# A change to a kernel

A Trainium2 kernel in raw Bass. Each change is traced through the code before it is run; then its result is given, and at the end why.

## The inputs

From the reference program:

~~~python
D_MODEL = 1024
BATCH = 1
SEQ = 2048
DEPTH = 1
GRID_W = 64
CTX_LEN = 256
N_BRANCH = 4
BR_W = D_MODEL // 4
HEAD_DIM = 64
N_HEADS = BR_W // HEAD_DIM
CHUNK = 128
NA_ROWS = 8
NA_COLS = 16
LORA_W = 64
LORA_A = 64
RW_IN = 3 * BR_W + LORA_W + LORA_A
POOL_WINDOWS = (2, 4, 8, 16)
EPS = 1e-6
GN_EPS = 64e-5
IN_COLS = 10 * BR_W + RW_IN + N_BRANCH * D_MODEL
SEGMENTS = (("gm_u", BR_W), ("gm_v", BR_W), ("gm_g", BR_W),
            ("na_q", BR_W), ("na_k", BR_W), ("na_v", BR_W), ("na_g", BR_W),
            ("rw_in", RW_IN), ("rw_g", BR_W),
            ("pl_p", BR_W), ("pl_g", BR_W),
            ("merge", N_BRANCH * D_MODEL))
kernel_name = "hybrid_gmlp_natten_rwkv7_pool_dit"
_drawn_inputs = setup_inputs
def setup_inputs(seed: int = 0) -> dict:
    key = jax.random.key(seed)
    ks = jax.random.split(key, 32)
    f32 = jnp.float32
    def nrm(k, shape, s):
        return jax.random.normal(k, shape, f32) * s
    L, D, H, N = DEPTH, D_MODEL, N_HEADS, HEAD_DIM
    return {
        "x": nrm(ks[0], (BATCH, SEQ, D), 1.0),
        "c": nrm(ks[1], (BATCH, D), 1.0),
        "ctx": nrm(ks[2], (BATCH, CTX_LEN, D), 1.0),
        "c_ctx": nrm(ks[3], (D,), 1.0),
        "ada_w": nrm(ks[4], (L, D, 3 * D), 0.5 * D ** -0.5),
        "ada_b": nrm(ks[5], (L, 3 * D), 0.02),
        "norm_g": 1.0 + nrm(ks[6], (L, D), 0.05),
        "w_in": nrm(ks[7], (L, D, IN_COLS), D ** -0.5),
        "gm_ln_g": 1.0 + nrm(ks[8], (L, H, N), 0.05),
        "gm_ln_b": nrm(ks[9], (L, H, N), 0.02),
        "gm_ws": nrm(ks[10], (L, H, CHUNK, CHUNK), CHUNK ** -0.5),
        "gm_bs": 1.0 + nrm(ks[11], (L, H, CHUNK), 0.05),
        "na_rpb": nrm(ks[12], (L, H, 2 * NA_ROWS - 1, 2 * NA_COLS - 1), 0.1),
        "rw_mu": jax.random.uniform(ks[13], (L, RW_IN), f32, 0.0, 1.0),
        "rw_w0": jax.random.uniform(ks[14], (L, 2, BR_W), f32, -6.0, -1.0),
        "rw_w2": nrm(ks[15], (L, 2, LORA_W, BR_W), 0.1),
        "rw_a0": nrm(ks[16], (L, 2, BR_W), 0.1),
        "rw_a2": nrm(ks[17], (L, 2, LORA_A, BR_W), 0.1),
        "rw_kk": 0.85 + nrm(ks[18], (L, BR_W), 0.05),
        "rw_ka": 1.0 + nrm(ks[19], (L, BR_W), 0.05),
        "rw_rk": nrm(ks[20], (L, H, N), 0.1),
        "rw_gn_g": 1.0 + nrm(ks[21], (L, BR_W), 0.05),
        "rw_gn_b": nrm(ks[22], (L, BR_W), 0.02),
        "pl_w": nrm(ks[23], (L, H, N, N), N ** -0.5),
        "pl_scale": 1.0 + nrm(ks[24], (L, BR_W), 0.1),
        "w_br": nrm(ks[25], (L, N_BRANCH, BR_W, D), BR_W ** -0.5),
        "w_out": nrm(ks[26], (L, D, D), D ** -0.5),
        "final_g": 1.0 + nrm(ks[27], (D,), 0.05),
    }
def setup_inputs(seed=0):
    import zlib
    import numpy as np
    out = dict(_drawn_inputs(seed))
    spreads = {}
    factors = {'ctx': 3.475,
     'c_ctx': 2.74,
     'ada_b': 3.502,
     'norm_g': 3.258,
     'gm_ln_g': 22.473,
     'gm_ln_b': 50.59,
     'gm_bs': 21.47,
     'na_rpb': 200.0,
     'rw_w2': 6.31,
     'rw_a0': 8.0,
     'rw_kk': 199.707,
     'rw_ka': 4.63,
     'rw_gn_g': 51.897,
     'rw_gn_b': 200.0,
     'pl_scale': 16.559}
    for name, (base, spread) in spreads.items():
        noise = np.random.default_rng([zlib.crc32(name.encode()), seed]).standard_normal(out[name].shape)
        drawn = base * np.exp(spread * noise) if base else spread * noise
        out[name] = __import__('jax').numpy.asarray(drawn.astype(out[name].dtype))
    for name, factor in factors.items():
        out[name] = (out[name] * factor).astype(out[name].dtype)
    return out
~~~

## The kernel

This version passes the check below. Parts that the changes do not touch are left out, as marked.

~~~python
import numpy as np
import concourse.bass as bass
from concourse import mybir
from contextlib import ExitStack
F32 = mybir.dt.float32
F32R = mybir.dt.float32r
ALU = mybir.AluOpType
ACT = mybir.ActivationFunctionType
AX = mybir.AxisListType
P = 128
D = 1024
KT = D // P
CTX = 256
SEQ = 2048
NT = CTX + SEQ
BLK = 512
NB = SEQ // BLK
BR = 256
CH = 64
# ... lines 20 to 22 left out
Z_CTX, Z_LAT = 1, CTX + 2
# ... lines 24 to 28 left out
    return nc.Fori(first, end, engines=bass.OrderedEngineSet([eng.engine]), hint_back_edge=True)
# ... lines 30 to 41 left out
def front_stage(nc, t, s):
# ... lines 43 to 51 left out
    with ExitStack() as ctx:
        sb = lambda name, shape, dt=F32: ctx.enter_context(nc.sbuf_tensor(name, shape, dt))
# ... lines 54 to 72 left out
        ps = ctx.enter_context(nc.psum_tensor("proj_ps", [P, 8, BLK], F32))
# ... lines 74 to 92 left out
        V, A, T, G = nc.vector, nc.scalar, nc.tensor, nc.gpsimd
# ... lines 94 to 102 left out
        def _(sp):
            def load_raw(q, at):
                k = slice(0, 4) if q in (A11, A21) else slice(4, 8)
                sp.dma_start(raw[:, q, :, :], w_cols[:, k, bass.ds(at + (P if q in (A21, A22) else 0), P)]).then_inc(raw_in[q], 16)
# ... lines 107 to 109 left out
            def store(q, col, half, n, gates):
                at = (half * 2 + (1 if q in (Z22, Z12) else 0)) * BLK
                to = t["gatesT"][:, :, at:at + BLK] if gates else t["zT"][:, :, Z_LAT + at:Z_LAT + at + BLK]
                to = to[(1 if q in (Z21, Z22) else 0):, :, :][bass.ds(col, 1), :, :]
                sp.dma_start(to.rearrange("a p t -> p (a t)"), zs[:, q, :]).then_inc(stored[q], 16)
            def turn_of(half, n, col, after, c=None, gates=None, rows=None):
# ... lines 116 to 127 left out
                def ctx_out(i):
                    if c is not None:
                        sp.wait_ge(c_ev, c * 2 + (i + 1))
                        sp.dma_start(t["zT"][bass.ds(col + i, 1), :, Z_CTX:Z_CTX + CTX].rearrange("a p t -> p (a t)"), zc[:, i, :]).then_inc(c_stored[i], 16)
# ... lines 132 to 149 left out
            def later_rows(n):
                sp.wait_ge(turned, n + NX)
                sp.dma_start(late, x_rows[:, bass.ds(n + NX, 1), :].rearrange("p a d -> p (a d)")).then_inc(row_in, 16)
# ... lines 153 to 156 left out
            def single(half, after):
# ... lines 158 to 163 left out
                sp.sem_inc(stored[Z21], 16)
                sp.sem_inc(stored[Z22], 16)
# ... lines 166 to 215 left out
        def _(pool):
            G.memset(s["ones"][:], 1.0).then_inc(ones_ready, 1)
# ... lines 218 to 221 left out
        def _(act):
# ... lines 223 to 238 left out
            def copy_turned(m):
                act.wait_ge(turned, m + 1)
                A.copy(st[:, 4:8, m * P:(m + 1) * P], ps[:, 5 if m % 2 == 0 else 3, :].rearrange("p (k t) -> p k t", k=4)).then_inc(copied_a, 1)
# ... lines 242 to 246 left out
            def split_w(turn, i):
# ... lines 248 to 254 left out
                A.copy(wh[:, i, :, :], raw[:, q, :, :]).then_inc(w_hi, 1)
            def split_h(half, o):
# ... lines 257 to 262 left out
                A.copy(hh[:, o, :, :], h_of(half, o)).then_inc(h_hi, 1)
# ... lines 264 to 267 left out
            def ctx_out(turn, c, i):
# ... lines 269 to 271 left out
                A.copy(zc[:, i, :], ps[:, 3 + i, 0:CTX]).then_inc(c_ev, 1)
# ... lines 273 to 286 left out
            A.copy(rows, ps[:, 0, :]).then_inc(rows_set, 1)
# ... lines 288 to 341 left out
            for i in range(2):
                A.copy(ch[:, i, :, :], craw[:, 4 * i:4 * i + 4, :]).then_inc(c_hi, 1)
# ... lines 344 to 346 left out
            A.copy(ch[:, 2, :, :], craw[:, 0:4, :]).then_inc(c_hi, 1)
# ... lines 348 to 370 left out
        def _(dve):
# ... lines 372 to 404 left out
            def evict(turn, n):
                q = {2: Z11, 4: Z22, 5: Z21, 6: Z12}.get(n)
                to = part[:, {0: 0, 1: 1, 3: 2}[n], :] if q is None else zs[:, q, :]
# ... lines 408 to 412 left out
                if n in (0, 2):
                    V.tensor_copy(to, ps[:, 0, :]).then_inc(ev, 1)
# ... lines 415 to 417 left out
                V.tensor_tensor(to, ps[:, BANK[n], :], part[:, {1: 0, 3: 0, 4: 2, 5: 0, 6: 1}[n], :], ALU.add).then_inc(ev, 1)
# ... lines 419 to 704 left out
class Results:
# ... lines 706 to 711 left out
    def done(self, ins, result):
        assert self.names[self.n % self.each] == result, (self.names[self.n % self.each], result)
        self.n += 1
        ins.then_inc(self.sem, 1)
    def after(self, eng, turn, result):
        eng.wait_ge(self.sem, turn * self.each + self.at[result])
    def earlier(self, eng, turn, result):
        if not isinstance(turn, int) or turn > 0:
            self.after(eng, turn - 1, result)
    def own(self, eng, turn, ins, result):
        self.done(ins, result)
        self.after(eng, turn, result)
class Turns:
    def __init__(self, ctx, nc, name, results, each=None, first=0, leaves_out=((), ())):
        self.sem = ctx.enter_context(nc.semaphore(name))
        self.each, self.first = each or len(results), first
        self.at = {r: n + 1 for n, r in enumerate(results)}
        assert len(self.at) == len(results) <= self.each
        self.made = [[r for r in results if r not in leaves_out[d]] for d in range(2)]
        self.adds, self.n = [], [0, 0]
        for d in range(2):
            ends = [self.at[r] - 1 for r in self.made[d][1:]] + [self.each + self.at[self.made[1 - d][0]] - 1]
            self.adds.append({r: e - self.at[r] + 1 for r, e in zip(self.made[d], ends)})
    def done(self, ins, d, *results):
        for result in results:
            want = self.made[d][self.n[d] % len(self.made[d])]
            assert want == result, (want, result)
            self.n[d] += 1
        ins.then_inc(self.sem, sum(self.adds[d][result] for result in results))
    def after(self, eng, unit, result, back=0):
        k = (self.first - back) * self.each + self.at[result]
        if isinstance(unit, tuple):
            n, d = unit
            eng.wait_ge(self.sem, n * (2 * self.each) + (d * self.each + k))
        else:
            eng.wait_ge(self.sem, unit + (k - self.each))
    def own(self, eng, unit, ins, result):
        self.done(ins, unit[1], result)
        self.after(eng, unit, result)
NC_ALL = NT // CH
RB = 256
LEVELS = (1, 2, 4, 8, 16, 32)
DECAY = -float(np.exp(-0.5))
def recurrence_local_stage(nc, t, s, chain):
    with ExitStack() as ctx:
        sb = lambda name, shape, dt=F32: ctx.enter_context(nc.sbuf_tensor(name, shape, dt))
        sem = lambda name: ctx.enter_context(nc.semaphore(name))
        zin, zf, nbr = sb("z_halo", [P, 7, RB + 2]), sb("z_mixed", [P, 7, RB]), sb("neighbours", [P, 7, RB])
        th = sb("tanh_w_lo", [CH, RB])
        kkr, ksq, kk, rrk, kds = (sb(n, [P, 2, RB]) for n in ("kk_raw", "kk_sq", "kk_unit", "r_rk", "kd_sum"))
        lw, aa, uu, L, Lx = (sb(n, [P, 2, RB]) for n in ("log_w", "a_tanh", "k_rate", "log_run", "log_before"))
        inc = lw
        EP = sb("e_padded", [P, 2, 2, RB // CH, CH + 1])
        EN, kka, kd = sb("e_neg", [P, 2, RB]), sb("kk_a", [P, 2, RB]), sb("k_d", [P, 2, 2, RB])
        nx, ny, nt, rx = sb("kk_norm_sq", [P, 8]), sb("kk_norm_inv", [P, 8]), sb("kk_norm_step", [P, 8]), sb("kk_norm_rows", [P, 8, CH])
        AR, Rk = sb("a_r_hat", [P, 2, 2, RB]), sb("r_hat_kept", [P, 2, 2, RB])
        Bh, Kh = sb("b_hat", [P, 2, RB]), sb("k_hat", [P, 2, RB])
        Vt = sb("v_rows", [P, 2, 2 * P])
        Bt, Kt = sb("b_rows", [P, 2, 2 * P]), sb("k_rows", [P, 2, 2 * P])
# ... lines 771 to 776 stand in the diff
        lev0 = sb("level_0_turned", [P, 2, CH])
        tri = sb("chunk_masks", [P, 2, 2, CH])
        run1, i64, J = sb("scan_keep", [P, 2, RB]), sb("ident_64", [P, CH]), s["heads"]
        mu, omu, hmu = sb("mu", [P, 7]), sb("one_less_mu", [P, 7]), sb("half_mu", [P, 7])
        par = sb("rw_params", [P, 7, 2])
        hpar = sb("rw_half_params", [P, 4, 2])
        hka, oka = sb("half_ka", [P, 2]), sb("one_less_half_ka", [P, 2])
        lora, lora_of = sb("lora", [P, 2 * P]), sb("lora_both", [P, 2, 2 * P])
        pad = sb("rpb_padded", [4 * NDR, 2 * GRID - 1])
        pad_set, rpb_in, pad_out = sem("rpb_pad_set"), sem("rpb_in"), sem("rpb_pad_out")
        ps = ctx.enter_context(nc.psum_tensor("rw_ps", [P, 8, BLK], F32))
        consts_in, consts_set, masks = sem("rw_params_in"), Signal(ctx, nc, "rw_consts_set"), Signal(ctx, nc, "rw_masks")
        z_in, g_stored, y_stored, b_stored = sem("rw_z_in"), sem("g_stored"), sem("y_stored"), sem("bonus_stored")
        U = 64
# ... lines 791 to 793 left out
        prep_v = Turns(ctx, nc, "prep_vector", [f"mix{j}" for j in mixes] + ["ksq", "nx", "lw", "L", "Lx", "inc"] + newton + ["kka1", "rx", "kd"]
                       + ["kds", "bt", "R", "kk", "kka0", "A", "B", "K", "bonus"], U,
                       leaves_out=(("Lx", "inc", "kka1", "kds", "bt", "bonus"), block_v + ["kka0"]))
        prep_a = Turns(ctx, nc, "prep_scalar", [f"scaled{j}" for j in mixes]
# ... lines 798 to 808 stand in the diff
                                                  "G4.", "K.", "X4.", "Z4.", "A.", "G5.", "MV.", "Z5.", "W.", "GY.", "PQ."])
        head_p = Turns(ctx, nc, "head_products", ["SB.", "SM."])
        nbr_set, pe_go, dve_go, kept_set, centre_set = (sem(n) for n in ("neighbours_set", "pe_go", "dve_go", "kept_identities_set", "centre_set"))
        pool_go, lora_set = sem("pool_go"), sem("first_lora_set")
        Pst, Qst, tot = chain["P"], chain["Q"], chain["tot"]
        block = ctx.enter_context(nc.Block())
        row = lambda a: a.rearrange("l (m p) -> p (l m)", p=P)
        NBLK = NT // RB
        first_block = lambda n: isinstance(n, int) and n == 0
        def units(eng, prologue, unit):
# ... lines 819 to 821 left out
            with hinted_loop(nc, eng, 1, NBLK - 1) as n:
                unit(n, 0, (n, 1))
                unit(n, 1, (n + 1, 0))
            unit(NBLK - 1, 0, (NBLK - 1, 1))
            unit(NBLK - 1, 1, None)
        @block.sync
        def _(sp):
            def load(n):
                if not first_block(n):
                    sp.wait_ge(nbr_set, n)
                    prep_a.after(sp, (n - 1, 0), "scaled5")
                c0 = 0 if first_block(n) else n * RB + 1
                sp.dma_start(zin[:], t["zT"][T_RW:T_RG, :, bass.ds(c0, RB + 2)].rearrange("k p t -> p k t")).then_inc(z_in, 16)
            load(0)
            for d in range(2):
                sp.dma_start(lora_of[0:CH, d, :], t["rw_w2"][0, d, :, :]).then_inc(consts_in, 16)
# ... lines 838 to 852 stand in the diff
            sp.wait_ge(pad_set, 1)
            sp.dma_start(pad[:, GRID - 16:GRID + 15], t["na_rpb"].rearrange("l h r c -> (l h r) c")).then_inc(rpb_in, 16)
            load(1)
            sp.wait_ge(rpb_in, 16)
            src = pad[:].rearrange("r (a c) -> r a c", a=1).to_broadcast([4 * NDR, GRID, 2 * GRID - 1])
            sp.dma_start(t["rpbPad"][:, :, 0:2 * GRID - 1], src).then_inc(pad_out, 16)
            turn(0, True)
            with hinted_loop(nc, sp, 1, NBLK - 2) as n:
# ... lines 861 to 866 stand in the diff
            sp.wait_ge(pad_out, 16)
        @block.gpsimd
        def _(pool):
            def neighbours(n):
                pool.wait_ge(z_in, n * 16 + 16)
# ... lines 872 to 877 stand in the diff
                for m in range(2):
                    last = nc.gpsimd.tensor_scalar(uu[:, m, :], aa[:, m, :], hka[:, m:m + 1], oka[:, m:m + 1], ALU.mult, ALU.add)
                prep_g.done(last, d, "u")
            def prologue():
                nc.gpsimd.memset(pad[:], 0.0).then_inc(pad_set, 1)
                one = s["ones"]
                for h in range(2):
                    rows = slice(h * CH, (h + 1) * CH)
                    masks.step(pool, nc.gpsimd.affine_select(out=i64[rows, :], in_=one[rows, 0:CH], compare_op=ALU.is_equal, fill=0.0, base=0,
# ... lines 887 to 908 left out
                for d in range(2):
                    masks.step(pool, nc.gpsimd.tensor_tensor(lev0[:, d, :], lev[:, 1 - d, 0, :], i64[:], ALU.add))
                pool.wait_ge(consts_in, 16 * 12)
                nc.gpsimd.tensor_copy(lora[:], lora_of[:, 0, :]).then_inc(lora_set, 1)
                key_rates(0, 0)
                prep_p.after(pool, (0, 0), "ta")
                nc.gpsimd.tensor_copy(lora[:], lora_of[:, 1, :]).then_inc(main_g.sem, main_g.each)
            eight = lambda m: m.rearrange("p (o t) -> p o t", o=1).to_broadcast([P, 8, CH])
            def unit(n, d, nxt):
                tiled = lambda a: a.rearrange("p q g m t -> p (q g m) t")
# ... lines 919 to 925 stand in the diff
                pool.sem_inc(pool_go, 1)
                main_g.done(nc.gpsimd.tensor_copy(tiled(X0[:]), eight(i64[:, :])), d, "X0.")
                if d == 0 and not (isinstance(n, int) and n == NBLK - 1):
                    neighbours(n + 1)
                prep_p.after(pool, nxt, "ta")
                pool.sem_inc(pool_go, 1)
                main_g.done(nc.gpsimd.tensor_copy(lora[:], lora_of[:, d, :]), d, "lora.")
                key_rates(*nxt)
                main_p.after(pool, (n, d), "G5.")
# ... lines 935 to 940 stand in the diff
        eights = lambda a: a.rearrange("p q g m t -> p q (g m) t")
        chunks = lambda a: a.rearrange("p a (c j) -> p (a c) j", j=CH)
        padded = lambda d, k: EP[:, d].rearrange("p a c j -> p (a c) j")[:, :, k:k + CH]
        @block.vector
        def _(dve):
# ... lines 946 to 951 left out
            eye = i64[:, :].rearrange("p (o t) -> p o t", o=1).to_broadcast([P, 8, CH])
            for kept in (MB, X0):
                V.tensor_copy(kept[:].rearrange("p q g m t -> p (q g m) t"), eye).then_inc(kept_set, 1)
# ... lines 955 to 958 left out
            consts_set.mark(V.tensor_scalar(hka[:], par[:, 1, :], 0.5, None, ALU.mult))
# ... lines 960 to 970 left out
            def decay(n, d):
# ... lines 972 to 975 left out
                if d:
                    end = chunks(L[:])[:, :, CH - 1:CH].to_broadcast([P, 8, CH])
# ... lines 978 to 982 left out
            def norms(n):
# ... lines 984 to 986 left out
                for i in range(3):
                    own(V.tensor_tensor(nt[:], ny[:], nx[:], ALU.mult), f"n{i}a")
                    own(V.scalar_tensor_tensor(nt[:], nt[:], -0.5, ny[:], ALU.mult, ALU.mult), f"n{i}b")
                    own(V.scalar_tensor_tensor(ny[:], nt[:], 1.5, ny[:], ALU.add, ALU.mult), f"n{i}c")
            def norm_rows(n):
                prep_v.done(V.tensor_copy(rx[:], ny[:].rearrange("p (k o) -> p k o", o=1).to_broadcast([P, 8, CH])), 0, "rx")
# ... lines 993 to 1002 left out
            def query_hat(n, d):
                prep_a.after(dve, (n, d), "EI")
                if not (first_block(n) and d == 0):
                    main_g.after(dve, (n, d), "R.", back=1)
                prep_v.done(V.tensor_tensor(chunks(AR[:, 1, :, :]), chunks(zf[:, 0:2, :]), padded(d, 1 - d), ALU.mult), d, "R")
            def hats(n, d):
# ... lines 1009 to 1016 left out
                if not (first_block(n) and d == 0):
                    main_p.after(dve, (n, d), "A.", back=1)
                done(V.scalar_tensor_tensor(chunks(AR[:, 0, :, :]), chunks(kk[:]), -1.0, padded(d, d), ALU.mult, ALU.mult), "A")
# ... lines 1020 to 1025 left out
            strict_of = lambda d: flat(tri[:, d, :, :]).rearrange("p (o k) -> p o k", o=1).to_broadcast([P, 8, 2 * CH])
            each_of = lambda mask: mask.rearrange("p (o k t) -> p o k t", o=1, k=1).to_broadcast([P, 2, 4, CH])
            pair_of = lambda bank, at: ps[:, bank:bank + 2, at:at + 256].rearrange("p q (k t) -> p q k t", t=CH)
            def first_scores(n, d):
                if not (first_block(n) and d == 0):
                    main_g.after(dve, (n, d), "MB.", back=1)
                head_p.after(dve, (n, d), "SB.")
                dve.sem_inc(dve_go, 1)
                head_v.done(V.copy_predicated(eights(MB[:]), bits(each_of(tri[:, d, 0, :])), pair_of(2, 0)), d, "MB.")
            def later_scores(n, d):
                head_v.done(V.tensor_tensor(eights(MR[:]), pair_of(2, 256), each_of(tri[:, d, 1, :]), ALU.mult), d, "MR.")
            def first_inverse(n, d):
                if not (first_block(n) and d == 0):
                    main_g.after(dve, (n, d), "X0.", back=1)
                head_p.after(dve, (n, d), "SM.")
                dve.sem_inc(dve_go, 1)
                head_v.done(V.copy_predicated(eights(X0[:]), bits(each_of(lev[:, d, 0, :])), pair_of(6, 0)), d, "X0.")
            def prologue():
# ... lines 1044 to 1053 left out
                for d in range(2):
                    ident = i64[:, :].rearrange("p (o t) -> p o t", o=1).to_broadcast([P, len(LEVELS) - 1, CH])
                    consts_set.step(dve, V.tensor_tensor(lev[:, d, 1:, :], lev[:, d, 1:, :], ident, ALU.add))
                dve.wait_ge(kept_set, 2)
                first_scores(0, 0)
                later_scores(0, 0)
# ... lines 1060 to 1080 stand in the diff
                        elif not first_block(n):
                            last_products(n - 1, 1, done)
                        if nxt and d:
                            mix(nxt[0], (6,))
                        main_p.after(dve, (n, d), "SK.")
                        done(V.tensor_tensor(MK[:].rearrange("p q g m a t -> p (q g m) (a t)"),
# ... lines 1087 to 1092 stand in the diff
                    if v == 3 and nxt:
                        if d:
                            norm_squares(nxt[0])
                        decay(*nxt)
# ... lines 1097 to 1110 left out
                if d == 0:
                    prep_p.after(dve, (n, 1), "bonus")
                    if not first_block(n):
# ... lines 1114 to 1116 left out
                    first_scores(*nxt)
                main_p.after(dve, (n, d), "GY.")
                if nxt:
                    later_scores(*nxt)
# ... lines 1121 to 1136 stand in the diff
            act.dma_start(mu[:], row(t["rw_mu"])).then_inc(consts_in, 16)
            act.dma_start(par[:, 0, :], row(t["rw_kk"])).then_inc(consts_in, 16)
            act.dma_start(par[:, 1, :], row(t["rw_ka"])).then_inc(consts_in, 16)
            act.dma_start(par[:, 2, :], t["rw_rk"].rearrange("l (m h) n -> (h n) (l m)", h=2)).then_inc(consts_in, 16)
# ... lines 1141 to 1143 left out
            def scaled(n):
                act.wait_ge(z_in, n * 16 + 16)
                if not first_block(n):
                    prep_v.after(act, (n - 1, 1), "bonus")
                for j in (6, 2, 3, 0, 1, 4, 5):
                    prep_a.done(A.activation(zf[:, j, :], zin[:, j, 1:RB + 1], ACT.Copy, scale=omu[:, j:j + 1]), 0, f"scaled{j}")
# ... lines 1150 to 1160 left out
            def rate(n, d, name, to, bias):
                prep_p.after(act, (n, d), name)
                for m in range(2):
                    prep_a.done(A.activation(to[:, m, :], ps[:, 6, m * RB:(m + 1) * RB], ACT.Tanh, scale=0.5, bias=hpar[:, bias + d, m:m + 1]),
# ... lines 1165 to 1168 left out
            def exp_down(n, d):
# ... lines 1170 to 1173 left out
                own(A.copy(tot[:, d, bass.ds(n * 4, 4), :].rearrange("p c (m o) -> p c m o", o=1),
                           EP[:, d].rearrange("p m c j -> p c m j")[:, :, :, edge:edge + 1]), "tot")
            def prologue():
# ... lines 1177 to 1184 left out
                act.sem_inc(main_a.sem, main_a.each)
            def unit(n, d, nxt):
                own = lambda ins, name: main_a.done(ins, d, name)
                def factor(to, name, bank):
                    main_p.after(act, (n, d), name)
                    own(A.copy(to.rearrange("p q g m t -> p q (g m t)"), ps[:, bank:bank + 2, 0:256]), name)
                def rows(to, name, sent):
                    main_p.after(act, (n, d), sent)
                    own(A.copy(flat(to[:]), ps[:, 7, :]), name)
# ... lines 1194 to 1197 left out
                factor(Z[:], "Z1.", 0)
# ... lines 1199 to 1203 left out
                factor(Z[:], "Z2.", 0)
# ... lines 1205 to 1210 left out
                factor(Z[:], "Z3.", 0)
                if d == 0:
                    main_p.after(act, (n, d), "V.")
                    own(A.copy(flat(Vt[:]), ps[:, 6, :]), "V.")
# ... lines 1215 to 1220 left out
                factor(Z[:], "Z4.", 0)
                if nxt and d == 0:
                    exp_down(*nxt)
                main_p.after(act, (n, d), "A.")
                own(A.copy(eights(WI[:, :, :, :, 0:CH]), ps[:, 6:8, 0:256].rearrange("p q (k t) -> p q k t", t=CH)), "At.")
                main_p.after(act, (n, d), "MV.")
                own(A.copy(eights(WI[:, :, :, :, CH:P]), ps[:, 4:6, 0:256].rearrange("p q (k t) -> p q k t", t=CH)), "MV.")
                factor(Z[:], "Z5.", 0)
# ... lines 1229 to 1241 stand in the diff
            mm = lambda o, l, r, start=True, stop=True: T.matmul(o, l, r, start=start, stop=stop)
            half = lambda h: slice(h * CH, (h + 1) * CH)
            tok = lambda g, c: slice(g * P + c * CH, g * P + (c + 1) * CH)
# ... lines 1245 to 1247 left out
            def go():
                pe.sem_inc(pe_go, 1)
            def w_lora(u, back):
                prep_a.after(pe, u, "th", back)
                go()
                for p in range(2):
                    last = mm(ps[:, 6, p * RB:(p + 1) * RB], lora[0:CH, p * P:(p + 1) * P], th[:])
                prep_p.done(last, 0, "tw")
            def a_lora(u, back):
                prep_a.after(pe, u, "tw1", back)
                go()
                for p in range(2):
                    last = mm(ps[:, 6, p * RB:(p + 1) * RB], lora[CH:P, p * P:(p + 1) * P], zf[CH:P, 6, :])
# ... lines 1261 to 1268 left out
            def norm_columns(u, back, *left_out):
                prep_v.after(pe, u, "rx", back)
                go()
                for g in range(2):
                    for p in range(2):
                        at, k = p * RB + g * P, g * 4 + p * 2
                        last = T.transpose(ps[:, 7, at:at + P], rx[:, k:k + 2, :].rearrange("p k t -> p (k t)"), s["ident"][:])
                prep_p.done(last, 0, "rnT", *left_out)
            def first_scores(u, back):
                prep_v.after(pe, u, "K", back)
                go()
                for g, m, q, c in tiles:
                    both = ps[half(c), 2 + q, :].rearrange("p (a k t) -> p a k t", a=2, t=CH)[:, :, g * 2 + m, :]
                    last = mm(both, Bh[half(q), m, tok(g, c)], AR[half(q), :, m, tok(g, c)])
                head_p.done(last, 0, "SB.")
            def first_inverse():
                go()
                for g, m, q, c in tiles:
                    at = (g * 2 + m) * CH
                    last = mm(ps[half(c), 6 + q, at:at + CH], AR[half(q), 0, m, tok(g, c)], Bh[half(q), m, tok(g, c)])
                head_p.done(last, 0, "SM.")
            def turned(src, name):
# ... lines 1291 to 1294 left out
                main_p.done(last, 0, name)
            def unit(u, more):
                done = lambda ins, name: main_p.done(ins, 0, name)
                def beside(v):
                    if v == 1:
                        go()
                        for g, m, q, c in tiles:
                            at = (g * 2 + m) * P
                            last = mm(ps[half(c), 6 + q, at:at + P], Kh[half(q), m, tok(g, c)], AR[half(q), :, m, tok(g, c)])
                        done(last, "SK.")
                    if v == 2:
                        main_v.after(pe, u, "MK.")
                        if more:
                            main_g.after(pe, u, "lora.", 1)
# ... lines 1309 to 1314 left out
                    if v == 4:
                        main_a.after(pe, u, "Bt.")
                        go()
                        turned(Kh, "K.")
                    if v == 5:
                        go()
                        for g, m, q, c in tiles:
                            at, vt = (g * 2 + m) * CH, m * P + q * CH
                            last = mm(ps[half(q ^ c), 4 + q, at:at + CH], MK[half(c), q, g, m, 0, :], Vt[half(c), g, vt:vt + CH])
                        done(last, "MV.")
                        main_a.after(pe, u, "At.")
                        if more:
                            norm_columns(u, -1)
                def between(v):
# ... lines 1329 to 1338 left out
                    if v == 4:
                        main_a.after(pe, u, "Kt.")
                        go()
                        for g in range(2):
                            for m in range(2):
                                at = (g * 2 + m) * CH
                                for q in range(2):
                                    for c in range(2):
                                        last = mm(ps[half(q ^ c), 6 + q, at:at + CH], AR[half(q), 0, m, tok(g, c)], i64[half(q), :])
                        done(last, "A.")
                for v in range(1, 6):
                    if v == 1:
                        head_v.after(pe, u, "X0.")
                    else:
                        main_a.after(pe, u, f"X{v - 1}.")
                    go()
                    for g, m, q, c in tiles:
                        at = (g * 2 + m) * CH
                        x = X0[half(c), q, g, m, :] if v == 1 else X[half(c), q, g, m, :]
                        last = mm(ps[z(v, q, c), 2 + at_z(v, q, c), at:at + CH], MB[half(c), q, g, m, :], x)
                    done(last, f"G{v}.")
                    beside(v)
                    if v == 1:
                        main_g.after(pe, u, "Z.")
                        main_a.after(pe, u, "Y1.", 1)
                    else:
                        main_a.after(pe, u, f"Z{v - 1}.")
                    if v == 3 and more:
                        prep_v.after(pe, u, "nx", -1)
                    main_v.after(pe, u, f"G{v}.")
                    go()
                    if v < 5:
                        for g, m, q, c in tiles:
                            at, j = (g * 2 + m) * CH, at_z(v, q, c)
                            last = mm(ps[half(c), 4 + q, at:at + CH], Z[z(v, q, c), j, g, m, :], G[z(v, q, c), j, g, m, :])
# ... lines 1374 to 1445 left out
L_W, L_ROWS = ((0, 2 * D), (0, 4 * D), (0, 6 * D), (1, 4 * D)), 2 * D
# ... lines 1447 to 1449 left out
def recurrence_stage(nc, t, s):
    with ExitStack() as ctx:
        with ExitStack() as under:
            s["late"] = under.enter_context(nc.sbuf_tensor("late_rows", [P, 2, LATE], F32))
        chain = {"P": ctx.enter_context(nc.sbuf_tensor("chunk_p", [P, 2, NC_ALL, 2, CH], F32)),
                 "Q": ctx.enter_context(nc.sbuf_tensor("chunk_q", [P, 2, NC_ALL, 2, CH], F32)),
                 "tot": ctx.enter_context(nc.sbuf_tensor("chunk_decay", [P, 2, NC_ALL, 2], F32)),
# ... lines 1457 to 1459 left out
def recurrence_chain_stage(nc, t, s, chain):
    with ExitStack() as ctx:
        sb = lambda name, shape, dt=F32: ctx.enter_context(nc.sbuf_tensor(name, shape, dt))
        sem = lambda name: ctx.enter_context(nc.semaphore(name))
        CL, CC, NCK = SEQ // CH, CTX // CH, BLK // P
        AHEAD, EACH, STEPS, NK = 2, 8, NC_ALL - 2, 2 * NCK * 2
# ... lines 1466 to 1471 left out
        sums, nx, ny, nt = sb("norm_sums", [P, NK]), sb("norm_var", [P, 2, NK]), sb("norm_root", [P, 2, NK]), sb("norm_step", [P, 2, NK])
# ... lines 1473 to 1477 left out
        ps = ctx.enter_context(nc.psum_tensor("chain_ps", [P, 8, BLK], F32))
# ... lines 1479 to 1506 left out
        V, A, T, G = nc.vector, nc.scalar, nc.tensor, nc.gpsimd
# ... lines 1508 to 1526 left out
        def _(sp):
# ... lines 1528 to 1541 left out
            def load_y(b):
# ... lines 1543 to 1548 left out
                sp.dma_start(gin[:, b % 2, 0:2, :], t["yT"][0, :, :, lat].rearrange("m p t -> p m t")).then_inc(y_in[b % 2], 16)
# ... lines 1550 to 1570 left out
            for g in range(4):
                sp.dma_start(bs[half(g % 2), g // 2, :], t["gm_bs"][0, g:g + 1, :].to_broadcast([CH, P])).then_inc(bias_in, 16)
# ... lines 1573 to 1794 left out
        def _(act):
# ... lines 1796 to 1803 left out
            for b in range(NB):
# ... lines 1805 to 1808 left out
                if b == 0:
                    act.wait_ge(wt_ps, 1)
                    A.copy(wt[:], ps[:, 5, :].rearrange("p (g t) -> p g t", g=4)).then_inc(wt_set, 1)
# ... lines 1812 to 1828 left out
            def spread_roots(b):
# ... lines 1830 to 1837 left out
                A.copy(by_head(flat(rows[:])), spread(ny[:, b % 2])).then_inc(root_a, 1)
# ... lines 1839 to 2014 left out
def attention_stage(nc, t, s):
# ... lines 2016 to 2018 left out
    with ExitStack() as ctx:
        sb = lambda name, shape, dt=F32: ctx.enter_context(nc.sbuf_tensor(name, shape, dt))
# ... lines 2021 to 2036 left out
        ps = ctx.enter_context(nc.psum_tensor("na_ps", [P, 8, BLK], F32))
# ... lines 2038 to 2051 left out
        V, A, T = nc.vector, nc.scalar, nc.tensor
# ... lines 2053 to 2071 left out
        def _(sp):
# ... lines 2073 to 2087 left out
            for first, end in PARTS:
                if first == PARTS[1][0]:
                    sp.wait_ge(gate_out, 16)
                    fp.after(sp, D // GRID - 1, "S")
                    sp.dma_start(q[:, 0, 0:D], t["gateRow"].rearrange("(a d) -> a d", a=1).to_broadcast([P, D])).then_inc(gate_in, 16)
# ... lines 2093 to 2115 left out
        def _(pool):
# ... lines 2117 to 2138 left out
            G = nc.gpsimd
            W = SEQ + 2 * EDGE
            mid = slice(EDGE, EDGE + SEQ)
            for p in range(2):
# ... lines 2143 to 2155 left out
                pool.sem_inc(diff_set, 1)
# ... lines 2157 to 2161 left out
            for k in range(KT):
                rows = s["wo_rows"][:, k * D:(k + 1) * D]
                G.tensor_tensor(rows, rows, q[:, 0, 0:D], ALU.mult).then_inc(scaled, 1)
# ... lines 2165 to 2167 left out
        def _(act):
# ... lines 2169 to 2180 left out
            def v_copy(n):
                act.wait_ge(v_turned, n + 1)
                A.copy(value_rows(n), turned_values(n)).then_inc(v_copied[0], 1)
# ... lines 2184 to 2340 left out
def merge_and_output_stage(nc, t, s):
    NP, NTT = 4, SEQ // P
    with ExitStack() as ctx:
        sb = lambda name, shape, dt=F32: ctx.enter_context(nc.sbuf_tensor(name, shape, dt))
# ... lines 2345 to 2358 left out
        ps = ctx.enter_context(nc.psum_tensor("late_ps", [P, 4, 2, BLK], F32))
# ... lines 2360 to 2372 left out
        V, A, T = nc.vector, nc.scalar, nc.tensor
# ... lines 2374 to 2379 left out
        def _(sp):
# ... lines 2381 to 2389 left out
            for n in range(NB):
                for i in range(4):
# ... lines 2392 to 2403 left out
                    if n == 0 and i == 1:
                        sp.dma_start(fg, t["final_g"].rearrange("(a d) -> a d", a=1).to_broadcast([P, D])).then_inc(fg_in, 16)
# ... lines 2406 to 2411 left out
        def _(act):
            def split_w(i, h):
                act.wait_ge(w_in[i][h], 16)
                A.copy(w_hi[:, i, :, h * BLK:(h + 1) * BLK], w_part(w, i, h)).then_inc(w_h, 1)
            def split_b(n, i):
                act.wait_ge(b_in[i % 2], 32 * n + 16 * (i // 2) + 16)
                A.copy(b_hi[i % 2], br[:, i % 2, :, :]).then_inc(b_h, 1)
# ... lines 2419 to 2432 left out
            for k in range(0, 4):
                A.copy(wo_hi[:, k, :], wo[:, k, :]).then_inc(wo_h, 1)
# ... lines 2435 to 2437 left out
            for k in range(4, KT):
                A.copy(wo_hi[:, k, :], wo[:, k, :]).then_inc(wo_h, 1)
# ... lines 2440 to 2442 left out
            for n in range(NB):
# ... lines 2444 to 2447 left out
                for p in range(NP):
# ... lines 2449 to 2451 left out
                    A.copy(pair(y_hi, p), pair(y, p)).then_inc(y_h, 1)
# ... lines 2453 to 2473 left out
        def _(dve):
# ... lines 2475 to 2486 left out
            def multiply(n, i, p):
                dve.wait_ge(gate_in[p][i % 2], 32 * n + 16 * (i // 2) + 16)
                dve.wait_ge(units, 16 * n + 4 * i + p + 1)
                to = gate(p) if i else pair(y, p)
                V.tensor_tensor(to, gate(p), ps[:, p, :, :], ALU.mult).then_inc(gated, 1)
# ... lines 2492 to 2652 left out
def merge_w_of(a, i):
    half, first = L_W[i]
# ... lines 2655 to 2670 left out
        ctx.enter_context(nc.allow_non_contiguous_dma(reason="parameters as columns"))
# ... lines 2672 to 2699 left out
~~~

## The check

Each version is built for the chip and then run in the instruction-level simulator with its race detector on. The run must end, and the outputs must be finite and agree with the reference within bounds. A version can fail by a data race, a semaphore race, a deadlock, NaN or inf, wrong values, a read of memory that it has not written, or a refusal by the build. The simulator fills memory that was never written with NaN and refuses most reads of bytes that still belong to an earlier tile.

## Change 1, to the kernel above

~~~diff
--- before.py
+++ after.py
@@ -771,6 +771,7 @@
         MB, MR, MK = sb("m_b", [P, 2, 2, 2, CH]), sb("m_r", [P, 2, 2, 2, CH]), sb("m_k", [P, 2, 2, 2, 2, CH])
         X0 = sb("inv_first", [P, 2, 2, 2, CH])
         X, Z, G = (sb(n, [P, 2, 2, 2, CH]) for n in ("inv", "inv_t", "inv_g"))
+        pst, yst2 = sb("p_stage", [P, 2, 2, P]), sb("y_stage_back", [P, 2, RB])
         WI, W = sb("w_in_rows", [P, 2, 2, 2, P]), sb("w_rows", [P, 2, 2, 2, P])
         gst, yst, bst = sb("g_stage", [P, 2, RB]), sb("y_stage", [P, 2, RB]), sb("bonus_stage", [P, 2, RB])
         lev = sb("level_masks", [P, 2, len(LEVELS), CH])
@@ -798,11 +799,11 @@
                        + ["th", "kkr0", "kkr1", "tw0", "tw1", "rrk0", "rrk1", "ta0", "ta1", "EI", "EN", "tot"], U,
                        leaves_out=((), block_a))
         prep_g = Turns(ctx, nc, "prep_pool", ["u"])
-        main_v = Turns(ctx, nc, "main_vector", ["G1.", "P0.", "Q0.", "P1.", "Q1.", "MK.", "G2.", "G3.", "G4.", "G5.", "Ya0.", "Gs0.", "Ya1.", "Gs1."],
-                       U, first=1, leaves_out=(("Ya0.", "Ya1."), ()))
+        main_v = Turns(ctx, nc, "main_vector", ["G1.", "Q0.", "Q1.", "MK.", "G2.", "y.", "G3.", "G4.", "G5.", "Gs0.", "Gs1."], U, first=1,
+                       leaves_out=((), ("y.",)))
         main_a = Turns(ctx, nc, "main_scalar", ["X1.", "Z1.", "X2.", "Z2.", "Bt.", "X3.", "Z3.", "V.", "Kt.", "X4.", "Z4.", "At.", "MV.", "Z5.",
-                                                "W0.", "W1.", "Y0.", "Y1."], U, first=1, leaves_out=((), ("V.", "Y0.", "Y1.")))
-        main_g = Turns(ctx, nc, "main_pool", ["Z.", "R.", "X0.", "lora.", "MB."], U, first=1)
+                                                "W0.", "W1.", "Y0.", "Y1.", "P."], U, first=1, leaves_out=((), ("V.",)))
+        main_g = Turns(ctx, nc, "main_pool", ["Z.", "R.", "P.", "X0.", "lora.", "MB."], U, first=1)
         head_v = Turns(ctx, nc, "head_vector", ["MB.", "MR.", "X0."], U)
         prep_p = Turns(ctx, nc, "prep_products", ["tw", "ta", "ks", "rnT", "bonus"])
         main_p = Turns(ctx, nc, "main_products", ["G1.", "SK.", "X1.", "Z1.", "G2.", "B.", "X2.", "Z2.", "G3.", "X3.", "Z3.", "V.",
@@ -838,15 +839,17 @@
                 sp.dma_start(lora_of[CH:P, d, :], t["rw_a2"][0, d, :, :]).then_inc(consts_in, 16)
             sp.dma_start(par[:, 4, :], row(t["rw_w0"][:, 1, :])).then_inc(consts_in, 16)
             sp.dma_start(par[:, 6, :], row(t["rw_a0"][:, 1, :])).then_inc(consts_in, 16)
+            def y_out(n):
+                main_v.after(sp, (n + 1, 0), "y.")
+                sp.dma_start(t["yT"][0, :, :, bass.ds(n * RB, RB)].rearrange("m p t -> p m t"), yst[:]).then_inc(y_stored, 16)
             def turn(n, more):
                 for d in range(2):
                     if d and more:
                         load(n + 2)
+                    if d == 0 and not first_block(n):
+                        y_out(n - 1)
                     main_v.after(sp, (n, d), "Gs1.")
                     sp.dma_start(t["gT"][d, :, :, bass.ds(n * RB, RB)].rearrange("m p t -> p m t"), gst[:]).then_inc(g_stored, 16)
-                    if d:
-                        main_v.after(sp, (n, 1), "Ya1.")
-                        sp.dma_start(t["yT"][0, :, :, bass.ds(n * RB, RB)].rearrange("m p t -> p m t"), yst[:]).then_inc(y_stored, 16)
                     if d == 0:
                         prep_v.after(sp, (n, 1), "bonus")
                         sp.dma_start(t["bonusT"][:, :, bass.ds(n * RB, RB)].rearrange("m p t -> p m t"), bst[:]).then_inc(b_stored, 16)
@@ -861,6 +864,7 @@
                 turn(n, True)
             turn(NBLK - 2, False)
             turn(NBLK - 1, False)
+            y_out(NBLK - 1)
             sp.wait_ge(g_stored, 16 * 2 * NBLK)
             sp.wait_ge(y_stored, 16 * NBLK)
             sp.wait_ge(b_stored, 16 * NBLK)
@@ -872,6 +876,14 @@
                 if not first_block(n):
                     prep_v.after(pool, (n - 1, 0), "mix5")
                 nc.gpsimd.tensor_tensor(nbr[:], zin[:, :, 0:RB], zin[:, :, 2:RB + 2], ALU.add).then_inc(nbr_set, 1)
+            def add_identity(n, d):
+                main_a.after(pool, (n, d), "P.")
+                pool.sem_inc(pool_go, 1)
+                to = Pst[:, d, bass.ds(n * 4, 4), :, :].rearrange("p (g c) m j -> p c g m j", c=2)
+                eye = i64[:, :].rearrange("p (a b j) -> p a b j", a=1, b=1).to_broadcast([P, 2, 2, CH])
+                for c in range(2):
+                    last = nc.gpsimd.tensor_tensor(to[:, c], pst[:, c].rearrange("p g (m j) -> p g m j", m=2), eye, ALU.add)
+                return last
             def key_rates(n, d):
                 prep_a.after(pool, (n, d), "ta1")
                 pool.sem_inc(pool_go, 1)
@@ -919,7 +931,12 @@
                 head_v.after(pool, (n, d), "MB.")
                 main_g.done(nc.gpsimd.tensor_tensor(tiled(Z[:]), tiled(MB[:]), eight(lev0[:, d, :]), ALU.mult), d, "Z.")
                 pool.sem_inc(pool_go, 1)
-                main_g.done(nc.gpsimd.tensor_copy(Rk[:, d], AR[:, 1]), d, "R.")
+                kept = nc.gpsimd.tensor_copy(Rk[:, d], AR[:, 1])
+                if d == 0 and first_block(n):
+                    main_g.done(kept, d, "R.", "P.")
+                else:
+                    main_g.done(kept, d, "R.")
+                    main_g.done(add_identity(n, 0) if d else add_identity(n - 1, 1), d, "P.")
                 if nxt is None:
                     return
                 main_p.after(pool, (n, d), "G1.")
@@ -935,6 +952,7 @@
                 pool.sem_inc(pool_go, 1)
                 main_g.done(nc.gpsimd.tensor_copy(tiled(MB[:]), eight(i64[:, :])), d, "MB.")
             units(pool, prologue, unit)
+            add_identity(NBLK - 1, 1).then_inc(pool_go, 1)
         N_MASKS = 1 + 8 * len(LEVELS) + 2 * 5 + 2
         V, A, T = nc.vector, nc.scalar, nc.tensor
         flat = lambda a: a.rearrange("p a b -> p (a b)")
@@ -1060,21 +1078,24 @@
                 first_inverse(0, 0)
                 dve.sem_inc(main_v.sem, main_v.each)
             def last_products(n, d, done):
-                main_p.after(dve, (n, d), "PQ.")
+                main_a.after(dve, (n, d), "P.")
                 prep_a.after(dve, (n, d), "tot")
                 for c in range(2):
                     pq = ps[:, c, :].rearrange("p (g q m j) -> p g q m j", g=2, q=2, m=2)
                     to = lambda st: st[:, d, bass.ds(n * 4, 4), :, :].rearrange("p (g c) m j -> p g c m j", c=2)[:, :, c, :, :]
                     tt = tot[:, d, bass.ds(n * 4, 4), :].rearrange("p (g c) (m o) -> p g c m o", c=2, o=1)[:, :, c, :, :]
-                    eye = i64[:, :].rearrange("p (a b j) -> p a b j", a=1, b=1).to_broadcast([P, 2, 2, CH])
-                    done(V.tensor_tensor(to(Pst), pq[:, :, 0, :, :], eye, ALU.add), f"P{c}.")
                     done(V.tensor_tensor(to(Qst), pq[:, :, 1, :, :], tt.to_broadcast([P, 2, 2, CH]), ALU.mult), f"Q{c}.")
+            def add_y(n, done):
+                if isinstance(n, int) and n < 0:
+                    done(V.tensor_copy(nt[:], hka[:, 0:1].to_broadcast([P, 8])), "y.")
+                    return
+                done(V.tensor_tensor(yst[:], yst[:], yst2[:], ALU.add), "y.")
             def unit(n, d, nxt):
                 done = lambda ins, *names: main_v.done(ins, d, *names)
                 for v in range(1, 6):
                     main_p.after(dve, (n, d), f"G{v}.")
                     mask = lev[:, d, v, :].rearrange("p (a b t) -> p a b t", a=1, b=1).to_broadcast([P, 2, 4, CH])
-                    done(V.tensor_tensor(eights(G[:]), ps[:, 2:4, 0:256].rearrange("p q (k t) -> p q k t", t=CH), mask, ALU.mult), f"G{v}.", *(("P0.", "Q0.", "P1.", "Q1.") if v == 1 and d == 0 and first_block(n) else ()))
+                    done(V.tensor_tensor(eights(G[:]), ps[:, 2:4, 0:256].rearrange("p q (k t) -> p q k t", t=CH), mask, ALU.mult), f"G{v}.", *(("Q0.", "Q1.") if v == 1 and d == 0 and first_block(n) else ()))
                     if v == 1:
                         if d:
                             last_products(n, 0, done)
@@ -1087,6 +1108,8 @@
                                              ps[:, 6:8, :].rearrange("p q (k t) -> p (q k) t", t=2 * CH), strict_of(d), ALU.mult), "MK.")
                         if nxt and d:
                             mix(nxt[0], (2, 3, 0))
+                    if v == 2 and d == 0:
+                        add_y(n - 1, done)
                     if v == 2 and nxt and d:
                         mix(nxt[0], (1, 4, 5))
                         key_squares(nxt[0])
@@ -1121,16 +1144,15 @@
                     first_inverse(*nxt)
                 main_g.after(dve, (n, d), "R.")
                 for c in range(2):
-                    main_a.after(dve, (n, 0), f"Y{c}.")
-                    if d:
-                        y = yst[:].rearrange("p m (g c t) -> p c g m t", g=2, c=2)[:, c]
-                        done(V.tensor_tensor(y, ps[:, 4 + c, 256:512].rearrange("p (g m t) -> p g m t", g=2, m=2), y, ALU.add), f"Ya{c}.")
+                    main_a.after(dve, (n, d), f"Y{c}.")
                     if c == 0 and not (first_block(n) and d == 0):
                         dve.wait_ge(g_stored, (n * 2 + d) * 16)
                     of_chunk = lambda a: a.rearrange("p m (g c t) -> p c g m t", g=2, c=2)[:, c]
                     done(V.tensor_tensor(of_chunk(gst[:]), ps[:, 4 + c, 0:256].rearrange("p (g m t) -> p g m t", g=2, m=2),
                                          of_chunk(Rk[:, d]), ALU.add), f"Gs{c}.")
             units(dve, prologue, unit)
+            main_a.after(dve, (NBLK - 1, 1), "Y1.")
+            main_v.done(V.tensor_tensor(yst[:], yst[:], yst2[:], ALU.add), 0, "G1.", "Q0.", "Q1.", "MK.", "G2.", "y.")
             last_products(NBLK - 1, 1, lambda ins, name: ins.then_inc(dve_go, 1))
         @block.scalar
         def _(act):
@@ -1229,13 +1251,16 @@
                 for q in range(2):
                     main_p.after(act, (n, d), "W.")
                     own(A.copy(W[:, q].rearrange("p g m t -> p (g m t)"), ps[:, q, :]), f"W{q}.")
-                if d == 0:
-                    main_p.after(act, (n, 0), "GY.")
-                    for c in range(2):
-                        if c == 0 and not first_block(n):
-                            act.wait_ge(y_stored, n * 16)
-                        own(A.copy(yst[:].rearrange("p m (g c t) -> p c g m t", g=2, c=2)[:, c],
-                                   ps[:, 4 + c, 256:512].rearrange("p (g m t) -> p g m t", g=2, m=2)), f"Y{c}.")
+                main_p.after(act, (n, d), "GY.")
+                if d == 0 and not first_block(n):
+                    act.wait_ge(y_stored, n * 16)
+                for c in range(2):
+                    own(A.copy((yst2 if d else yst)[:].rearrange("p m (g c t) -> p c g m t", g=2, c=2)[:, c],
+                               ps[:, 4 + c, 256:512].rearrange("p (g m t) -> p g m t", g=2, m=2)), f"Y{c}.")
+                main_p.after(act, (n, d), "PQ.")
+                if not (first_block(n) and d == 0):
+                    main_g.after(act, (n, d), "P.")
+                own(A.copy(pst[:], ps[:, 0:2, :].rearrange("p c (g i k) -> p c g i k", g=2, i=2)[:, :, :, 0, :]), "P.")
             units(act, prologue, unit)
         @block.tensor
         def _(pe):
~~~

### Trace

1. Hunks, in order.
- `pst` [128,2,2,128] and `yst2` [128,2,256] are added in SBUF, 2048 B per partition each.
- `main_v` loses P0, P1, Ya0 and Ya1 and gains "y.", left out for d=1. `main_a` gains "P." and now makes Y0 and Y1 in both directions. `main_g` gains "P." after "R.".
- SP: the `yT` store moves to `y_out(n-1)` at the start of turn n, with a last `y_out(NBLK - 1)`.
- - Pool: `add_identity` reads `pst` and writes `Pst`, once per unit after the first and once at the end.
- DVE: `last_products` keeps only Q from banks 0 and 1; `add_y` adds `yst2` to `yst`; Ya is gone; a final add is inserted.
- ACT: it copies Y from banks 4 and 5 in both directions and P from banks 0 and 1.

2. Counts of `main_v`. Each direction spans 64 and the prologue adds 64. For d=0 the positions are G1 1, Q0 2, Q1 3, MK 4, G2 5, y 6, G3 7, G4 8, G5 9, Gs0 10, Gs1 11. Gs1 adds 64-11+1 = 54. For d=1, G2 adds 6-5+1 = 2. The code order for d=0 is G1 (with Q0, Q1 attached at block 0), otherwise `last_products`, then MK, G2, `add_y`. For d=1 it is the same without y. Every `want == result` assertion is met.
The last `done(..., 0, "G1.", "Q0.", "Q1.", "MK.", "G2.", "y.")` finds the d=0 list at its start and adds 6. The value becomes 64 + 9*128 + 6 = 1222. `y_out(8)` waits for (9,0) "y.", which is 9*128 + 64 + 6 = 1222. They agree.

3. Counts of `main_a` and `main_g`. In `main_a`, Y1 stays at 18 and P is at 19. P adds 64-19+1 = 46, and for d=1 Z3 covers the missing V with 2. ACT makes Y0, Y1, P in that order after W1. PE's `main_a.after(pe, u, "Y1.", 1)` keeps position 18, and its first trip is served by the prologue's 64.
In `main_g` the order Z, R, P, X0, lora, MB matches the Pool code. Block 0, d=0 gives `"R.", "P."` to one instruction. The last unit returns after P, as its list permits. These close.

4. Is `yst` complete when it is added? For block 3: ACT copies `yst` at (3,0) and `yst2` at (3,1). DVE at the end of (3,1) executes `main_a.after(dve, (n, d), f"Y{c}.")`, so both Y1 values have arrived before `add_y(3)` at (4,0), v=2. After the loop there is also an explicit wait for (8,1) Y1.
On the first trip `n-1` is the integer -1, and DVE copies `hka[:, 0:1]` into `nt`, which has eight columns as the broadcast has. `hka` was set before the prologue and is followed by two `consts_set.step` waits. `norms` uses `nt` only under the chain of `own`. Block 1's squares are issued at (0,1), v=3, long after: PE waits for G3 of (0,0), which lies past y, and DVE then waits for G4. Neither a read nor a write of `nt` is left unordered.

5. Can ACT overwrite either Y buffer early? `yst` at (n,0) is protected by `act.wait_ge(y_stored, n * 16)`. At n=1 this needs store 0, which SP issues at turn 1 after y of (1,0); at n=8 it needs 128, which stores 0 to 7 give. Store n is issued only after y of (n+1,0), and that is after ACT's wait for stores up to n-1 only if the trip is right: Y of (n,0) waits for n stores, DVE waits for Y of (n,0), and y of (n+1,0) follows. So at most one store is in flight, and a multiple of 16 means complete data, as the Trainium skill's DMA page requires.
`yst2` at (n,1) is written after GY of (n,1). PE reached it after waiting for main_v G3 of (n,0), position 7, past y at 6. The DVE read has therefore finished.

6. Does the moved store make a cycle on SP? Turn n for d=0 waits for y of (n,0), then Gs1 of (n,0); DVE makes them in that order. Y of (n,0) on ACT waits for `y_out(n-1)`, which needs only v=2 of the same unit. In front of it SP has `load(n+1)` from turn n-1, which needs `scaled5` of block n and `nbr_set`, both belonging to the preparation of block n, which precedes its main work. Turns 0, loop 1 to 6, 7 and 8 give stores 0 to 7, and the extra call gives the ninth; the end waits for 144. No cycle.

7. `pst`. Writer: `own(A.copy(pst[:], ...), "P.")` after PQ. Reader: Pool after `main_a.after(pool, (n, d), "P.")`. Reuse: ACT at (n,d) waits for main_g P of (n,d), which is the add for the previous unit. At (0,1) this is 64+64+3 = 131, raised when `add_identity(0,0)` ends. At (1,0) it is the add of (0,1). At (8,1) it is the add of (8,0), and the call after `units` handles (8,1). All 18 pieces are written.
The increment sits on the second of two Pool instructions. Each core works through its instructions in order, and by the Trainium skill's GPSIMD page an instruction completes only when all eight cores report, so the second completion covers the first. The two do not read each other's output.

8. Legality and shapes. GpSimd must not touch PSUM; its operands are `pst`, `i64` and `Pst`, all SBUF. `pst[:, c]` becomes [128,2,2,64], `to[:, c]` is [128,2,2,64] with chunk g*2+c, and `eye` matches. ACT's source takes 512 columns as (g 2)(i 2)(k 128) and i=0, which is the old q=0 part with k=(m j). The values equal the old P plus identity.

9. Bank conflicts. Banks 4 and 5: ACT Y0 finishes before DVE reads bank 4, Y1 before bank 5. PE's next write there, at v=1, follows waits for Y1 back one and main_v G1, and G1 follows Gs1 of the unit before. Banks 0 and 1: DVE's Q waits for ACT's P, so the two reads do not meet. PE's wait before refilling banks 0 and 1 stands in lines left out; ACT's read precedes Q1, so any wait on Q1 or later covers it.

10. Could Pool, ACT and PE block one another? Pool at (n,d) issues Z and R before waiting for ACT's P of the previous unit. That P needs PQ, a main_g P already raised earlier in the previous Pool unit, and Y. DVE's Gs needs R of its own unit, raised before the wait. X0, lora and MB come later, but X0 waits on G1 and MB on G5 of the new unit anyway, and lora on `ta` for `nxt`. In the printed lines ACT's work for `nxt` stands before W, so waiting for PQ withholds nothing that PQ needs. No cycle is found.

11. Space grows by 4096 B per partition. The printed buffers of this stage come to about 115 KiB and the chain buffers to about 73 KiB, but the tensors kept in `s` are left out, so the total cannot be formed.

12. Weighing: no fault found. The riskiest new access is ACT's rewrite of `pst`; it closes on `main_g.after(act, (n, d), "P.")`. What remains open is the unseen PE wait on banks 0 and 1 and the unseen space total. The forecast is that the version passes.

Verdict before the run: it passes the check (chance of passing: 85 in 100).

### Result

The version passed the check. It also gave the right result on a Trainium2 chip.

## Why change 1 passed

A near version deadlocked:

~~~text
DeadlockException: Deadlock detected!
simulate(): machine quiescent with 7 timeline(s) still parked — deadlock:
  Core 0: ACT waits for SP, SP waits for DVE, DVE waits for ACT.
  The program has branches, so an instruction said to be still to come may never run.
  Core 0: ACT is stuck at I-6138 (TensorCopy, kernel.py:1258): y_stored (Sem169) is 0 and must be >= 16. SP I-4763 (DMACopy, kernel.py:844) would add 16, but comes 4 instructions after I-15041, where SP is stuck; 3 more instructions would add to it.
[cut]
~~~

From that version to this one:

~~~diff
--- before.py
+++ after.py
@@ -847,8 +847,8 @@
                     if d and more:
                         load(n + 2)
+                    if d == 0 and not first_block(n):
+                        y_out(n - 1)
                     main_v.after(sp, (n, d), "Gs1.")
                     sp.dma_start(t["gT"][d, :, :, bass.ds(n * RB, RB)].rearrange("m p t -> p m t"), gst[:]).then_inc(g_stored, 16)
-                    if d == 0 and not first_block(n):
-                        y_out(n - 1)
                     if d == 0:
                         prep_v.after(sp, (n, 1), "bonus")
~~~

The near version broke at the place where SP stores `yT`. In block n, ACT may not overwrite `yst` before `act.wait_ge(y_stored, n * 16)` is met, so at n=1 it needs store 0. DVE then needs that Y: before Gs it executes `main_a.after(dve, (n, d), f"Y{c}.")`. SP's `main_v.after(sp, (n, d), "Gs1.")` needs those Gs results. The store must therefore be issued before SP waits for Gs1 of (n,0).

In this version `y_out(n - 1)` stands in front of that wait. It needs only "y." of (n,0), which DVE makes at v=2, before the Y waits of the same unit, so the ring stays open.

The near version had the two lines after the `gT` store. Its message gives the closed ring: "ACT waits for SP, SP waits for DVE, DVE waits for ACT". ACT stands at `y_stored` 0, needing 16, which is n=1. SP I-4763, the copy that would add 16, comes 4 instructions after I-15041, where SP is stuck. That I-15041 is the Gs1 wait, and that DVE stands at the Y wait, is likely; the shown part does not print them. The rule comes from the code and the message: an engine's queue cannot reach a store behind a wait that depends on that store.

The trace in hindsight. The forecast was right. Step 6 decided it: SP waits for "y." of (n,0), then Gs1, "DVE makes them in that order", and ACT's Y waits for `y_out(n-1)`, which needs only v=2 of the same unit. The near version's deadlock confirms that this order is what matters. Step 9 rested on left-out lines for PE's refill of banks 0 and 1, step 10 on left-out ACT and PE lines, and step 11 left the space total open. The pass settles the build and the simulator's checks of these; the separate chip run gave the right result.

To carry over. When a store moves to a later turn and another engine waits for that store before refilling its buffer, check that the store is issued ahead of every wait on its own queue that depends on the refill.
